# A change to a kernel

A Trainium2 kernel in raw Bass. Each change is traced through the code before it is run; then its result is given, and at the end why.

## The inputs

From the reference program:

~~~python
D_MODEL = 1024
BATCH = 1
SEQ = 1024
DEPTH = 1
CHUNK = 64
Q_BLOCK = 128
EPS = 1e-6
POOL_WIDTH = D_MODEL // 4
POOL_WINDOWS = (2, 4, 8, 16)
POOL_GROUPS = len(POOL_WINDOWS)
POOL_GROUP = POOL_WIDTH // POOL_GROUPS
GLA_WIDTH = D_MODEL // 4
GLA_HEADS = 4
GLA_HEAD_DIM = GLA_WIDTH // GLA_HEADS
GLA_GATE_RANK = 16
GLA_TAU = 16.0
FOX_WIDTH = D_MODEL - POOL_WIDTH - GLA_WIDTH
FOX_HEAD_DIM = 64
FOX_HEADS = FOX_WIDTH // FOX_HEAD_DIM
D_FF = ((-(-8 * D_MODEL // 3)) + 255) // 256 * 256
IN_SIZES = (POOL_WIDTH,
            GLA_WIDTH, GLA_WIDTH, GLA_WIDTH, GLA_WIDTH,
            GLA_GATE_RANK,
            FOX_WIDTH, FOX_WIDTH, FOX_WIDTH,
            FOX_HEADS)
IN_WIDTH = sum(IN_SIZES)
CTX_LEN = 256
GRID_W = 64
N_MIXERS = 3
N_ATTN = (DEPTH + 2) // N_MIXERS
N_FNET = (DEPTH + 1) // N_MIXERS
N_RWKV = DEPTH // N_MIXERS
NORM_EPS = 1e-6
DA_HEADS = 8
DA_HEAD_DIM = D_MODEL // DA_HEADS // 2
ROPE_BASE = 10000.0
SUBLN_EPS = 1e-5
FN_GROUPS = 8
def setup_inputs(seed=0):
    out = dict(first_inputs(seed))
    for name, value in second_inputs(seed + 1).items():
        if name != "x":
            out[name + "_2"] = value
    return out
def setup_inputs(seed=0):
    import zlib
    import numpy as np
    out = dict(_drawn_inputs(seed))
    spreads = {}
    factors = {'ln1': 3.414,
     'b_a': 3.943,
     'gla_gn': 8.0,
     'ln2': 4.226,
     'ln_f': 2.736,
     'ctx_2': 4.021,
     'c_ctx_2': 2.996,
     'norm_gain_2': 8.0,
     'ada_b_2': 3.912,
     'final_gain_2': 7.858,
     'da_lam_q_2': 8.0,
     'da_lam_k_2': 8.0,
     'da_subln_gain_2': 22.206}
    for name, (base, spread) in spreads.items():
        noise = np.random.default_rng([zlib.crc32(name.encode()), seed]).standard_normal(out[name].shape)
        drawn = base * np.exp(spread * noise) if base else spread * noise
        out[name] = jnp.asarray(drawn.astype(out[name].dtype))
    for name, factor in factors.items():
        out[name] = (out[name] * factor).astype(out[name].dtype)
    return out
~~~

## The kernel

This version passes the check below. Parts that the changes do not touch are left out, as marked.

~~~python
import math
from collections import namedtuple
from contextlib import ExitStack
import numpy as np
import concourse.bass as bass
from concourse import mybir
F32 = mybir.dt.float32
F32R = mybir.dt.float32r
U32 = mybir.dt.uint32
ACT = mybir.ActivationFunctionType
ALU = mybir.AluOpType
AX = mybir.AxisListType
P = 128
D = 1024
KT = D // P
SEQ = 1024
# ... lines 17 to 46 left out
def next_place(nc):
    return (nc.sbuf_base + 31) // 32 * 32
# ... lines 49 to 56 left out
        self.wh = self.sb("w_hi", [P, 2, D], F32R)
        at = self.wl_at = nc.sbuf_base
        self.wl = self.sb("w_lo", [P, 2, D], F32R)
        assert nc.sbuf_base - at == 8 * D
        self.wraw = nc.alloc_sbuf_tensor_at("w_whole", [P, 2, D], F32, offset=at)
        self.cols = self.sb("cols_sb", [P, NCOLS], F32)
# ... lines 63 to 68 left out
        self.ps = [self.psum[:, i * 512:(i + 1) * 512] for i in range(8)]
# ... lines 70 to 80 left out
        self.core, self.name, self.stack = core, name, ExitStack()
# ... lines 82 to 90 left out
class Weights:
    def __init__(self, ph, core, bufs, last, pieces, raws=2):
        self.in_place = raws == 0
        self.raw = core.wraw if self.in_place else ph.sb("w_raw", [P, raws, D], F32)
        self.raw_of = [b % max(raws, 1) if raws else b for b in range(2)]
        self.core, self.bufs, self.last, self.pieces = core, bufs, last, pieces
        self.loaded = [ph.sem(f"w_loaded{b}") for b in range(2)]
        self.hi = [ph.sem(f"w_hi{b}") for b in range(2)]
        self.lo = [ph.sem(f"w_lo{b}") for b in range(2)]
        self.piece_done = ph.sem("piece_done")
# ... lines 101 to 104 left out
    def load(self, sync, i, c, src):
# ... lines 106 to 116 left out
        sync.dma_start(self.raw[:, self.raw_of[b], :], src).then_inc(self.loaded[b], 16)
    def wait_free(self, eng, i, c):
        b = self.bufs[c]
        before = [x for x in range(c) if self.bufs[x] == b]
        if before:
            eng.wait_ge(self.piece_done, (i + 1) * self.pieces + self.last[before[-1]] + 1)
        else:
            final = [x for x in range(len(self.bufs)) if self.bufs[x] == b][-1]
            eng.wait_ge(self.piece_done, i * self.pieces + self.last[final] + 1)
    def round_hi(self, act, i, c):
        b = self.bufs[c]
        act.wait_ge(self.loaded[b], self.nth(i, c) * 16 + 16)
        if not self.in_place:
            self.wait_free(act, i, c)
        act.activation(self.core.wh[:, b, :], self.raw[:, self.raw_of[b], :], ACT.Copy).then_inc(self.hi[b], 1)
# ... lines 132 to 134 left out
    def subtract_lo(self, pool, i, c):
        b = self.bufs[c]
        pool.wait_ge(self.hi[b], self.nth(i, c) + 1)
        pool.tensor_tensor(self.core.wl[:, b, :], self.raw[:, self.raw_of[b], :], self.core.wh[:, b, :].bitcast(F32),
                           ALU.subtract).then_inc(self.lo[b], 1)
    def start_pieces(self, pe):
        pe.sem_inc(self.piece_done, self.pieces)
# ... lines 142 to 144 left out
    def contract(self, pe, c, out, hi, lo, at, n, k):
        b = self.bufs[c]
        wh, wl = self.core.wh[:, b, k * P:(k + 1) * P], self.core.wl[:, b, k * P:(k + 1) * P]
        rh, rl = hi[:, k, at:at + n], lo[:, k, at:at + n]
        pe.matmul(out, wh, rh, start=(k == 0), stop=False)
        pe.matmul(out, wh, rl, start=False, stop=False)
        last = pe.matmul(out, wl, rh, start=False, stop=(k == KT - 1))
        if k == KT - 1:
            last.then_inc(self.piece_done, 1)
# ... lines 154 to 192 left out
    def __init__(self, ph, core, y, hi, lo, groups, width, gain, bias=None, first_bank=0, slots=None, tmp=None):
        self.core, self.y, self.hi_t, self.lo_t = core, y, hi, lo
# ... lines 195 to 198 left out
        self.hi = ph.sem("h_hi")
        self.lo = ph.sem("h_lo")
        self.tmp_done = ph.sem("h_tmp") if bias else None
        self.tmp = tmp if tmp is not None else ph.sb("h_tmp", [P, 2, width * P], F32) if bias else None
    def pe(self, pe, g, ks=range(KT)):
# ... lines 204 to 213 left out
    def act(self, act, g, ks=range(KT)):
# ... lines 215 to 220 left out
    def dve(self, dve, g, ks=range(KT)):
# ... lines 222 to 236 left out
class MixerWeights:
    FRONT, FRONT_PIECES, PAIR_PIECES = 9, 18, 6
    SOURCE = (0, 3, 4, 5, 6, 7, 8, 9, 10)
    def __init__(self, ph, core, first_raw):
        self.core = core
        self.loaded = [ph.sem(f"w_loaded{b}") for b in range(2)]
        self.hi = [ph.sem(f"w_hi{b}") for b in range(2)]
        self.lo = [ph.sem(f"w_lo{b}") for b in range(2)]
        self.piece_done = ph.sem("piece_done")
        self.first_raw = first_raw
        self.first_loaded, self.half_hi, self.half_lo = (ph.sem(n) for n in ("w_first_loaded", "w_half_hi", "w_half_lo"))
# ... lines 248 to 257 left out
    def behind(self, j):
        return ((0, 13, self.pool_done(1), 9), (1, 10, self.pool_done(3), 10))[j]
    def done(self, i, p):
        return i * self.PAIR_PIECES + self.FRONT_PIECES + p + 1
    def pool_done(self, m):
        return 4 * self.PAIR_PIECES + self.FRONT_PIECES + m + 1
    def load(self, sync, tile, src):
        b, use, free, _ = tile
        if not (isinstance(free, int) and free == 0):
            sync.wait_ge(self.piece_done, free)
        sync.dma_start(self.core.wraw[:, b, :], src).then_inc(self.loaded[b], 16)
    HALVES = (slice(0, HALF), slice(HALF, D))
# ... lines 270 to 281 stand in the diff
                                              (self.half_lo, self.lo[b])):
            pool.wait_ge(ready, count)
            pool.tensor_tensor(self.core.wl[:, b, cols], self.first_raw[:, cols],
# ... lines 285 to 300 stand in the diff
        w = self.core.wh[:, b, :].rearrange("p (k c) -> p k c", k=KT)
        raw = self.core.wraw[:, b, :].rearrange("p (k c) -> p k c", k=KT)
        return w[:, :, 0:self.GATES], w[:, :, self.GATES:P], raw[:, :, 0:self.GATES]
    def round_gates(self, act, tile):
        b, use = tile[:2]
        hi, _, raw = self.gate_parts(b)
        act.wait_ge(self.loaded[b], use * 16 + 16)
        act.activation(hi, raw, ACT.Copy).then_inc(self.hi[b], 1)
    def subtract_gates(self, pool, tile):
        b, use = tile[:2]
        hi, lo, raw = self.gate_parts(b)
        pool.wait_ge(self.hi[b], use + 1)
        pool.tensor_tensor(lo, raw, hi.bitcast(F32), ALU.subtract).then_inc(self.lo[b], 1)
    def contract_gates(self, pe, tile, out, at, k):
# ... lines 315 to 317 left out
        if k == KT - 1:
            last.then_inc(self.piece_done, 1)
# ... lines 320 to 322 left out
    def contract(self, pe, tile, out, at, k):
        b = tile[0]
        wh, wl = self.core.wh[:, b, k * P:(k + 1) * P], self.core.wl[:, b, k * P:(k + 1) * P]
        rh, rl = self.core.hh[:, k, at:at + HALF], self.core.hl[:, k, at:at + HALF]
        pe.matmul(out, wh, rh, start=(k == 0), stop=False)
        pe.matmul(out, wh, rl, start=False, stop=False)
        last = pe.matmul(out, wl, rh, start=False, stop=(k == KT - 1))
        if k == KT - 1:
            last.then_inc(self.piece_done, 1)
def mixers(core, mix, mix_at, gates):
    nc, d, ps = core.nc, core.d, core.ps
    PAIRS, UNITS = 4, 16
    SLOTS, PIECE_BANK, O_BANK, FIRST_BANKS = 32, 7, 6, (6, 7)
    V_BANKS, FIRST_V_BANKS = (7, 3), (6, 3)
    COUNT = [0, 0, 0, 3, 5, 1, 1, 1, 5, 1, 1, 1, 1, 1, 1, 2, 1, 1, 1, 1, 4, 1, 1, 1, 5, 2, 2, 2, 2, 0, 0, 0]
    FIRST_IN_SLOT = {4: 5, 5: 1, 6: 1, 7: 1, 8: 2}
    assert len(COUNT) == SLOTS and sum(COUNT) == 6 * KT
# ... lines 340 to 352 stand in the diff
    HALVES = 2 * len(RowProjection.PARTLY)
    early_before = lambda t: sum(n for slot, n in EARLY_COUNT.items() if slot < t)
    early_units = {t: [(u // 2, u % 2) for u in range(early_before(t), early_before(t + 1))] for t in EARLY_COUNT}
    early_ends = {t: [a for a, n in us if n == 1] for t, us in early_units.items()}
    assert early_before(SLOTS) == 2 * HALVES and len(EARLY_BANK) == HALVES
    with Phase(core, "fox") as ph, Phase(core, "gla") as pg, Phase(core, "gate") as pa, Phase(core, "in") as pi:
        qk_at = next_place(nc)
        qk = GatedScores(ph)
        next_rows = core.next_rows
        v_at = next_place(nc)
        v = ph.sb("v_hi_lo", [P, 2 * SEQ], F32R)
        v_parts = v[:, :].rearrange("p (t q m) -> p t q m", t=NT, q=4)
# ... lines 365 to 370 stand in the diff
        large_at = next_place(nc)
        pe_l = ph.sb("p_large", [P, 4, SEQ], F32)
        pt_at = next_place(nc)
# ... lines 374 to 388 left out
        over = lambda name, shape, at, dt=F32: nc.alloc_sbuf_tensor_at(name, shape, dt, offset=at)
# ... lines 390 to 406 left out
        part = lambda pr, j: qkvg0[:, j, :] if pr == 0 else (qk1[:, 0, :], qk1[:, 1, :], v1[:, :], g1[:, :])[j]
# ... lines 408 to 423 left out
        ws = MixerWeights(ph, core, mix[:, 0, :])
# ... lines 425 to 427 left out
        s_xp = [ph.sem(f"x_again{t}") for t in range(HALVES // 2)]
        s_early_lo, s_early_mm, s_early_sum, s_early_st = (ph.sem(n) for n in ("early_lo", "early_mm", "early_sum", "early_stored"))
        tr = Transposes(pi, core, y, core.hh, core.hl, 2, 4, lambda k: core.cols[:, C_LN1 + k:C_LN1 + k + 1])
# ... lines 431 to 437 left out
        mean_of = lambda t: [t in ts for ts in MEANS].index(True)
# ... lines 439 to 442 left out
        s_f, s_fact, s_spread = pa.sem("f_step"), pa.sem("f_act"), pa.sem("f_spread")
# ... lines 444 to 449 stand in the diff
        s_om, s_oev, s_sm, s_rs, s_y = (pg.sem(n) for n in ("o_mm", "o_act", "squares_mm", "rstd", "y_step"))
        names = ("parts gates_hi gate_rows k_copied consts_r staged q_hi k_hi q_done k_done v_turned v_hi v_done f_rows "
# ... lines 452 to 462 left out
        half = lambda p: slice((p % 2) * HALF, (p % 2 + 1) * HALF)
# ... lines 464 to 469 left out
        with nc.Block() as block:
            @block.sync
            def _(sync):
# ... lines 473 to 505 left out
                sync.wait_ge(s["v_turned"], 2 * PAIRS)
                sync.wait_ge(ws.hi[1], 10)
                sync.dma_start(second_raw, d["w_o"][RowProjection.EARLY[1], :, :]).then_inc(ws.loaded[1], 16)
                ws.load(sync, ws.behind(0), d["w_o"][RowProjection.EARLY[0], :, :])
                sync.wait_ge(ws.piece_done, ws.pool_done(3))
                for n, t in enumerate(RowProjection.PARTLY):
                    sync.dma_start(x_plus[n], d["x"][t, :, :]).then_inc(s_xp[n], 16)
                sync.wait_ge(s["scored"], PAIRS * UNITS)
                for k in RowProjection.LOADED_BEFORE:
                    sync.dma_start(next_rows[:, k, :], d["w_o"][k, :, :]).then_inc(s["w_o_loaded"], 16)
                for n, t in enumerate(RowProjection.PARTLY):
                    sync.wait_ge(s_early_sum, 2 * n + 2)
                    sync.dma_start(d["x_plus"][t, :, :], x_plus[n]).then_inc(s_early_st, 16)
                sync.wait_ge(s_early_st, 16 * len(RowProjection.PARTLY))
                sync.wait_ge(s["w_o_loaded"], 16 * len(RowProjection.LOADED_BEFORE))
            @block.gpsimd
            def _(pool):
# ... lines 523 to 547 left out
                def body(i, more):
                    for slot in range(SLOTS):
# ... lines 550 to 554 left out
                        if not more and slot == 2:
                            ws.subtract_lo(pool, ws.pool(1))
# ... lines 557 to 567 left out
                            lag_sum(0, slot - 8)
                        if slot == 10:
# ... lines 570 to 576 stand in the diff
                        if slot == 19:
                            lag_sum(1, 0)
# ... lines 579 to 586 left out
                pool.dma_start(core.cols[:, :], d["cols"]).then_inc(s_first, 16)
# ... lines 588 to 609 left out
            def _(act):
# ... lines 611 to 621 left out
                def copy(p):
                    act.wait_ge(ws.piece_done, p + 1)
# ... lines 624 to 634 left out
                def absolute():
                    for n in range(4):
                        act.wait_ge(s_lm, n + 1)
                        act.activation(ab[:, n // 2, half(n)], ps[n][:, :], ACT.Abs,
                                       bias=core.cols[:, C_BA + n // 2:C_BA + n // 2 + 1]).then_inc(s_abs, 1)
# ... lines 640 to 686 left out
                def stage(n, p, bank=PIECE_BANK):
                    act.wait_ge(ws.piece_done, ws.done(n, p))
# ... lines 689 to 719 left out
                def pool_copy(m):
                    act.wait_ge(ws.piece_done, ws.pool_done(m))
                    act.activation(u[:, m // 2, half(m)], ps[PIECE_BANK][:, :], ACT.Copy).then_inc(s_u, 1)
                def pool_scale(m):
                    c = m // 2
                    act.wait_ge(s_pm, m + 1)
                    act.activation(mix[:, c, half(m)], ps[MIX_BANK[m]][:, :], ACT.Copy,
                                   scale=core.cols[:, C_POOL + c:C_POOL + c + 1]).then_inc(s_pscaled, 1)
# ... lines 728 to 736 stand in the diff
                        act.wait_ge(ws.piece_done, ws.pool_done(3))
                        act.activation(core.hh[:, k, tokens], mix[:, k, tokens], ACT.Copy).then_inc(s["feat_hi"], 1)
                def body(i, more):
                    for slot in range(SLOTS):
                        h, j = slot // 16, slot % 16
                        if more and slot in (3, 11):
                            ws.round_hi(act, ws.pair(i + 1, (0, 3, 11).index(slot)))
                        if not more and slot == 2:
                            ws.round_hi(act, ws.pool(1))
                        if not more and slot in POOL_COPY:
                            pool_copy(POOL_COPY.index(slot))
                        if not more and slot in POOL_SCALE:
                            pool_scale(POOL_SCALE.index(slot))
# ... lines 750 to 755 left out
                                piece(i + 1, slot)
                            turned(i, h, 0, 0)
                        if j >= 8:
                            for kt in second_turns[j]:
                                turned(i, h, 1, kt)
                        if not more and slot in ROUND_SLOTS + EARLY_HI + OTHER_HI:
                            early_act(slot)
                        if not more:
                            continue
                        if j != 4:
                            piece(i + 1, slot)
# ... lines 767 to 769 left out
                            k_hi(i + 1, slot - 26)
                        if slot == 30:
# ... lines 772 to 780 stand in the diff
                table_of_roots()
                square(0)
# ... lines 783 to 787 left out
                ws.round_hi(act, ws.front(1))
# ... lines 789 to 835 left out
                ws.round_hi(act, ws.pair(0, 1, first=True))
# ... lines 837 to 841 left out
                ws.round_hi(act, ws.pair(0, 2, first=True))
# ... lines 843 to 846 left out
                k_hi(0, 0)
                k_hi(0, 1)
# ... lines 849 to 858 stand in the diff
                first = Steps(dve, s_step)
                f = Steps(dve, s_f)
# ... lines 861 to 866 left out
                def mean(j):
                    on_act = [t for t in MEANS[j] if t in SQUARES_ACT]
                    if on_act:
                        dve.wait_ge(s_ss, SQUARES_ACT.index(on_act[-1]) + 1)
# ... lines 871 to 953 left out
                def gate_rows(i, h):
                    qk.gates_of_queries(dve, h, gates[:, :], sel[:, 2 * i + h, :]).then_inc(s["f_rows"], 1)
# ... lines 956 to 966 left out
                def early_sums(slot):
                    for a in early_ends.get(slot, ()):
                        dve.wait_ge(s_xp[a // 2], 16)
                        dve.wait_ge(s_early_mm, a + 1)
                        dve.tensor_tensor(x_half(a), ps[EARLY_BANK[a]][:, :], x_half(a), ALU.add).then_inc(s_early_sum, 1)
                def maxes(i, h, qb):
                    dve.wait_ge(s["scored"], i * UNITS + h * 8 + qb + 1)
                    at = score_at(qb)
                    dve.tensor_reduce(nm[:, qb % 2:qb % 2 + 1], core.psum[:, at:at + (qb + 1) * P], AX.X, ALU.max,
                                      negate=True).then_inc(s["maxed"], 1)
                def recip(i, h, qb):
                    dve.wait_ge(s["probs"], i * UNITS + h * 8 + qb + 3)
                    dve.reciprocal(rs[:, qb % 2:qb % 2 + 1], rs[:, qb % 2:qb % 2 + 1]).then_inc(s["recips"], 1)
# ... lines 980 to 985 left out
                def output(i, h, g):
                    dve.wait_ge(s["pv_done"], nth_pt(i, h, g, nkt[g] - 1) + 3)
                    r, rest = slice(h * DH, (h + 1) * DH), slice((1 - h) * DH, (2 - h) * DH)
# ... lines 989 to 992 left out
                def last_output(i):
# ... lines 994 to 999 left out
                    for n in range(2):
                        dve.wait_ge(s["o_rest"], i * 4 + 5 + n)
# ... lines 1002 to 1011 stand in the diff
                            if j:
                                recip(i, h, j - 1)
                        if j == 8:
                            recip(i, h, 7)
# ... lines 1016 to 1034 left out
                            k_lo(i + 1, slot - 26)
                        if slot == 30:
# ... lines 1037 to 1042 stand in the diff
                        last_output(i)
                dve.sem_inc(s["pt_lo"], 2)
# ... lines 1045 to 1116 left out
                    k_lo(0, z)
# ... lines 1118 to 1123 stand in the diff
                pe.sem_inc(s["pt_turned"], 12)
                pe.sem_inc(s["pv_done"], 2)
                def project(a, b):
                    for unit in range(a, b):
# ... lines 1128 to 1130 left out
                        if k == 0:
# ... lines 1132 to 1135 left out
                            elif 3 <= p < ws.FRONT_PIECES + 2:
# ... lines 1137 to 1219 left out
                def contract_pool(m, k):
                    if k == 0:
                        if m == 0:
                            ws.wait_half(pe, PAIRS)
# ... lines 1224 to 1227 left out
                        else:
                            pe.wait_ge(s["v_done"], 2 * PAIRS)
# ... lines 1230 to 1236 left out
                def early_product(a, n):
                    k, t, c = RowProjection.EARLY[n], RowProjection.PARTLY[a // 2], a % 2
                    if a == 0:
                        ws.wait_tile(pe, ws.behind(n))
# ... lines 1241 to 1243 left out
                    elif n == 0:
                        before = [b for b in range(a) if EARLY_BANK[b] == EARLY_BANK[a]]
# ... lines 1246 to 1252 stand in the diff
                    if n == 1:
                        last.then_inc(s_early_mm, 1)
# ... lines 1255 to 1263 left out
                def score(i, h, qb):
                    pe.wait_ge(s["probs"], i * UNITS + h * 8 + qb + (-1 if qb in (2, 3) else 1))
                    if qb == 0:
                        pe.wait_ge(s["pt_lo"], nth_pt(i, h, 0, 0) + 1)
                        pe.wait_ge(s["f_rows"], 2 * i + h + 1)
# ... lines 1269 to 1313 left out
                def body(i, more):
# ... lines 1315 to 1317 left out
                    for slot in range(SLOTS):
# ... lines 1319 to 1321 left out
                        if not more and slot in (17, 19):
                            pe.wait_ge(s_pscaled, (17, 19).index(slot) + 1)
# ... lines 1324 to 1327 left out
                        if not more and slot == 21:
                            pe.wait_ge(s_early_sum, EARLY_BANK.index(5) + 1)
# ... lines 1330 to 1421 left out
class RowProjection:
# ... lines 1423 to 1425 left out
    PARTLY = range(4, NT)
    def __init__(self, ph, core, feat, w_src, raw, wh, wl):
        self.core, self.feat, self.w_src, self.raw, self.wh, self.wl = core, feat, w_src, raw, wh, wl
        self.loaded = [ph.sem(f"row_loaded{k}") for k in range(KT)]
# ... lines 1430 to 1432 left out
    def sync(self, sync):
        for k in self.ORDER:
            if k in self.LOADED_BEFORE:
                sync.sem_inc(self.loaded[k], 16)
            else:
                sync.dma_start(self.raw[:, k, :], self.w_src[k, :, :]).then_inc(self.loaded[k], 16)
    def act(self, act):
        for k in self.ORDER:
            if k in self.LATE:
                act.activation(self.core.hh[:, k, :], self.feat[:, k, :], ACT.Copy).then_inc(self.fhi, 1)
            if k not in self.LOADED_BEFORE:
                act.wait_ge(self.loaded[k], 16)
            act.activation(self.wh[:, k, :], self.raw[:, k, :], ACT.Copy).then_inc(self.whi, 1)
    def row_rest(self, eng, k):
        eng.wait_ge(self.whi, self.ORDER.index(k) + 1)
# ... lines 1448 to 1469 left out
    def wait_row(self, pe, k):
        if k in self.ON_DVE:
            pe.wait_ge(self.wlo_dve, self.ON_DVE.index(k) + 1)
        else:
            pe.wait_ge(self.wlo, self.ON_POOL.index(k) + 1)
    def pe_first(self, pe):
# ... lines 1476 to 1480 left out
        for k in rows:
            self.wait_row(pe, k)
            if k in self.LATE:
                pe.wait_ge(self.flo, self.LATE.index(k) + 1)
# ... lines 1485 to 1498 left out
class ModulatedTurn:
    ON_ACT = (1, 3, 6)
    def __init__(self, ph, core, rows, hi, lo, tmp, gain, bias):
        self.core, self.rows, self.hi_t, self.lo_t, self.tmp, self.gain, self.bias = core, rows, hi, lo, tmp, gain, bias
        self.ready, self.turned, self.hi, self.lo, self.whole_act, self.whole_dve = (
            ph.sem(n) for n in ("t_ready", "t_turned", "t_hi", "t_lo", "t_whole_act", "t_whole_dve"))
# ... lines 1505 to 1525 left out
    def dve(self, dve, g, k):
# ... lines 1527 to 1537 left out
        o = slice(g * HALF, (g + 1) * HALF)
        dve.tensor_tensor(self.lo_t[:, k, o], self.tmp[:, n % 2, :], self.hi_t[:, k, o].bitcast(F32), ALU.subtract)\
           .then_inc(self.lo, 1)
class QuadrantProducts:
    ORDER = ("p1", "p6", "p5", "p7", "p2", "p3", "p4")
    FROM_T = {"p5": 1, "p6": 2, "p7": 3, "p4": 4}
    BANK = {"p1": 0, "p2": 0, "p6": 1, "p7": 2, "p4": 2, "p5": 3, "p3": 3}
    FIRST = ("p1", "p6", "p5", "p7")
# ... lines 1546 to 1552 stand in the diff
        slots = {"p1": (80, 82), "p6": (84, 86), "p5": (88, 90), "p7": (92, 94)}
        hi_at = {q: mix_at + 1024 * a for q, (a, _) in slots.items()}
        lo_at = {q: mix_at + 1024 * b for q, (_, b) in slots.items()}
        for n, q in enumerate(("p2", "p3", "p4")):
# ... lines 1557 to 1559 left out
        self.t_raw = {q: place(f"gu_{q}_whole", [P, HALF], lo_at[q]) for q in ("p5", "p6", "p7")}
        self.t_raw["p4"] = place("gu_p4_whole", [P, HALF], mix_at + 120 * 1024)
        self.silu_first = place("gu_silu_first", [P, HALF], mix_at + 122 * 1024)
        self.raw = place("gu_w_next", [P, 2, D], mix_at + 96 * 1024)
# ... lines 1564 to 1585 left out
    def prepared(self, what):
        return self.PREPARED.index(what) + 1
    def load(self, sync, i):
        if not (isinstance(i, int) and i == 1):
            sync.wait_ge(self.s["lo"], self.nth(i - 1, "p3"))
        for c in range(2):
            sync.dma_start(self.raw[:, c, :], self.core.d["w_gu"][2 * i + c, :, :]).then_inc(self.s["loaded"], 16)
    def store_first(self, sync, i):
        if isinstance(i, int) and i == 0:
            sync.wait_ge(self.s["prepared"], self.prepared("hid1"))
        else:
            sync.wait_ge(self.s["summed"], self.summed(i, "hid1"))
        sync.dma_start(self.hid_dram[i, :, 0:HALF], self.hid[:, 0:HALF]).then_inc(self.s["stored1"], 16)
    def store_second(self, sync, i):
        if isinstance(i, int) and i == 0:
            sync.wait_ge(self.s["prepared"], self.prepared("hid2"))
        else:
            sync.wait_ge(self.s["summed"], self.summed(i, "hid2"))
        sync.dma_start(self.hid_dram[i, :, HALF:SEQ], self.hid[:, HALF:SEQ]).then_inc(self.s["stored2"], 16)
    def sums_of_weights(self, dve, i):
        s = self.s
        dve.wait_ge(s["loaded"], 32 * i)
# ... lines 1608 to 1610 left out
        dve.tensor_tensor(self.t_raw["p7"][:, :], self.b22, self.b12, ALU.subtract).then_inc(s["t"], 1)
# ... lines 1612 to 1615 left out
    def round_w(self, act, i, q):
        if q in self.plain:
            act.wait_ge(self.s["loaded"], 32 * i)
# ... lines 1619 to 1622 left out
        if not (isinstance(i, int) and i == 1):
            act.wait_ge(self.s["done"], self.nth(i - 1, q))
        act.activation(self.w_hi[q][:, :], src, ACT.Copy).then_inc(self.s["hi"], 1)
    def rest_w(self, pool, i, q):
        src = self.plain[q] if q in self.plain else self.t_raw[q][:, :]
        pool.wait_ge(self.s["hi"], self.nth(i, q))
# ... lines 1629 to 1635 stand in the diff
        if q == "p2":
            pe.wait_ge(s["evicted"], self.evicted(i, "p1"))
        if q == "p3":
            pe.wait_ge(s["summed"], self.summed(i, "v"))
        if q == "p4":
            pe.wait_ge(s["summed"], self.summed(i, "c22"))
        if not first:
            if q == "p1":
                pe.wait_ge(s["evicted"], self.evicted(i - 1, "silu1"))
            before = {"p6": "u", "p5": "up1", "p7": "c21"}.get(q)
            if before:
                pe.wait_ge(s["summed"], self.summed(i - 1, before))
        out = self.core.ps[self.BANK[q]][:, :]
# ... lines 1649 to 1656 stand in the diff
        last.then_inc(s["done"], 1)
    def copy_p1(self, act, i):
        act.wait_ge(self.s["done"], self.nth(i, "p1"))
        if not (isinstance(i, int) and i == 1):
            act.wait_ge(self.s["summed"], self.summed(i - 1, "c21"))
        act.activation(self.u[:, :], self.core.ps[0][:, :], ACT.Copy).then_inc(self.s["evicted"], 1)
    def silu_of_first(self, act, i):
        act.wait_ge(self.s["done"], self.nth(i, "p2"))
        if not (isinstance(i, int) and i == 1):
            act.wait_ge(self.s["summed"], self.summed(i - 1, "hid1"))
# ... lines 1667 to 1679 left out
    def add_p7(self, dve, i):
        dve.wait_ge(self.s["summed"], self.summed(i, "v"))
        dve.wait_ge(self.s["done"], self.nth(i, "p7"))
        dve.tensor_tensor(self.v[:, :], self.core.ps[2][:, :], self.v[:, :], ALU.add).then_inc(self.s["summed"], 1)
    def first_half(self, dve, i):
        o = self.hid[:, 0:HALF]
        dve.wait_ge(self.s["stored1"], 16 * i)
        dve.wait_ge(self.s["done"], self.nth(i, "p3"))
# ... lines 1688 to 1701 left out
def second_half(core, ph, pg, pd, mix, mix_at, hid, hid_at):
    nc, d, ps = core.nc, core.d, core.ps
# ... lines 1704 to 1707 left out
    over = lambda name, shape, at, dt=F32: nc.alloc_sbuf_tensor_at(name, shape, dt, offset=at)
# ... lines 1709 to 1726 left out
    raw = over("down_w_raw", [P, 2, D], raw_at)
# ... lines 1728 to 1745 left out
    ws = Weights(pg, core, [0, 1], [1, 3], 4, raws=0)
    hid_dram = nc.dram_tensor("kept_hid", (FT, P, SEQ), F32, kind="Internal").ap()
    qp = QuadrantProducts(pg, core, lambda name, shape, at, dt=F32: over(name, shape, at, dt), mix_at, hid_dram)
    token_rows = lambda t: y[:, t, :].rearrange("p (k n) -> p k n", k=KT)
    whole_of = lambda ts, k: y[:, ts, :].rearrange("p t (k n) -> p t k n", k=KT)[:, :, 4 * k:4 * k + 4, :]
    whole11, whole12, whole21, whole22 = (whole_of(slice(4 * t, 4 * t + 4), k) for t in range(2) for k in range(2))
    by_token_tile = lambda ap: ap.rearrange("p k (t n) -> p t k n", t=4)
    s_whole = pg.sem("h_whole")
    s1, s2, s4 = (by_token_tile(qp.s_raw[q][:, :, :]) for q in ("p5", "p6", "p3"))
    s_cond, s_ada, s_ada_done, s_mods, s_gate_st = (pg.sem(n) for n in ("cond", "ada_loaded", "ada_done", "mods", "gate_stored"))
    S_HI_COND, MODS_DONE, GATE_DONE = 5, 2, 3
    s_cx, s_css, s_cms, s_ct, s_chi, s_clo, s_hc_st, s_hc = (
        pg.sem(f"ctx_{n}") for n in ("loaded", "squares_and_root", "means_and_rows", "turned", "hi", "whole_and_lo", "kept",
# ... lines 1759 to 1763 left out
    loaded = [pd.sem(f"w_loaded{b}") for b in range(2)]
# ... lines 1765 to 1786 left out
    def load_feature(sync, g, n, b):
        sync.dma_start(feat[:, b, :], hid_dram[n, :, g * HALF:(g + 1) * HALF]).then_inc(loaded[b], 16)
    def sync_program(sync):
# ... lines 1790 to 1801 left out
        def tile(i, last=False):
# ... lines 1803 to 1806 left out
            if isinstance(i, int) and i == 1:
                sync.wait_ge(qp.s["prepared"], qp.prepared("s3_lo"))
# ... lines 1809 to 1827 left out
        for b in range(2):
            sync.dma_start(raw[:, b, :], d["w_down"][b, :, :]).then_inc(loaded[b], 16)
        sync.wait_ge(qp.s["lo"], qp.nth(LAST_TILE, "p3"))
# ... lines 1831 to 1836 left out
        for g in range(2):
            def body(i, first, last):
# ... lines 1839 to 1841 left out
                for b in range(2):
                    sync.wait_ge(wlo, g * FT + 2 * i + b + 1)
                    sync.dma_start(raw[:, b, :], d["w_down"][2 * i + b, :, :]).then_inc(loaded[b], 16)
# ... lines 1845 to 1871 left out
    def pool_program(pool):
# ... lines 1873 to 1913 left out
        for g in range(2):
            def body(i, first, last):
                for b in range(2):
                    hi, lo = weights(g, first, last, b)
                    pool.wait_ge(whi, g * FT + 2 * i + b + 1)
                    pool.tensor_tensor(lo, raw[:, b, :], hi.bitcast(F32), ALU.subtract).then_inc(wlo, 1)
# ... lines 1920 to 1926 left out
    def weights(g, first, last, b):
        wh, wl = (last_wh, last_wl) if g and last else (first_wh, first_wl) if first and not g else (core.wh, core.wl)
# ... lines 1929 to 1944 left out
    def act_program(act):
# ... lines 1946 to 1957 left out
        def silu(p):
            act.wait_ge(ws.piece_done, first_done(p))
# ... lines 1960 to 1964 left out
        act.wait_ge(qp.s["prepared"], qp.prepared("s2"))
        round_s("p6", qp.s_raw["p6"][:, :, :])
        act.wait_ge(qp.s["prepared"], qp.prepared("s4"))
# ... lines 1968 to 1971 left out
        act.wait_ge(qp.s["prepared"], qp.prepared("s1"))
        round_s("p5", qp.s_raw["p5"][:, :, :])
        qp.round_w(act, 1, "p7")
        act.wait_ge(ws.piece_done, 8)
        act.activation(by_token_tile(qp.a["p7"][0]), whole11, ACT.Copy).then_inc(qp.s["s_hi"], 1)
# ... lines 1977 to 2021 left out
        def first_hi(act):
            act.wait_ge(s_hc_st, 64)
            act.wait_ge(qp.s["done"], qp.nth(LAST_TILE, "p5"))
            for b in range(2):
                act.wait_ge(loaded[b], 32)
                act.activation(weights(0, True, False, b)[0], raw[:, b, :], ACT.Copy).then_inc(whi, 1)
# ... lines 2028 to 2030 left out
        for g in range(2):
            def body(i, first, last):
                for b in range(2):
# ... lines 2034 to 2036 left out
                    act.wait_ge(loaded[b], (g * (FT // 2) + i) * 32 + 32)
                    if not (g and last):
                        act.wait_ge(mm, n + 1)
                    act.activation(weights(g, first, last, b)[0], raw[:, b, :], ACT.Copy).then_inc(whi, 1)
# ... lines 2041 to 2082 left out
    def dve_program(dve):
# ... lines 2084 to 2112 left out
        def gated(p):
            dve.wait_ge(qp.s["evicted"], p + 1)
            dve.wait_ge(ws.piece_done, first_done(p + 2))
            o = qp.hid[:, p * HALF:(p + 1) * HALF]
            dve.tensor_tensor(o, ps[2 + p][:, :], o, ALU.mult).then_inc(qp.s["prepared"], 1)
# ... lines 2118 to 2121 left out
        def sum_of_tokens(behind, out, a, b, op=ALU.subtract):
            dve.wait_ge(qp.s["prepared"], qp.prepared(behind))
            dve.tensor_tensor(out, a, b, op).then_inc(qp.s["prepared"], 1)
        dve.wait_ge(s_st[NT // 2 - 1], 32)
        dve.wait_ge(tr.lo, KT * NT)
        o = slice((NT - 1) * P, NT * P)
        dve.tensor_tensor(token_rows(NT - 1), core.hh[:, :, o].bitcast(F32), core.hl[:, :, o].bitcast(F32), ALU.add)\
           .then_inc(qp.s["prepared"], 1)
        dve.wait_ge(s_whole, NT + 1)
# ... lines 2131 to 2151 stand in the diff
                qp.gate_of_second(dve, i - 1)
                qp.second_half(dve, i - 1)
                if isinstance(i, int) and i == 2:
# ... lines 2155 to 2161 left out
            if isinstance(i, int) and i in TWICE:
# ... lines 2163 to 2235 left out
    def pe_program(pe):
        ws.start_pieces(pe)
        op.pe_first(pe)
        first, second = range(0, 4), range(4, KT)
# ... lines 2240 to 2268 left out
        def tile(i):
            for q in qp.ORDER:
                if isinstance(i, int) and i == 1:
                    if q == "p1":
                        pe.wait_ge(qp.s["evicted"], 1)
                    if q == "p6":
                        pe.wait_ge(qp.s["evicted"], 2)
                        pe.wait_ge(qp.s["prepared"], qp.prepared("s2_lo"))
# ... lines 2277 to 2287 stand in the diff
        pe.wait_ge(s_cms, CTX_ROWS)
        for k in range(KT):
# ... lines 2290 to 2366 left out
class HeadWeights:
# ... lines 2368 to 2370 left out
    def __init__(self, ph, core):
        self.core = core
        self.loaded = [ph.sem(f"w_loaded{b}") for b in range(2)]
        self.hi = [ph.sem(f"w_hi{b}") for b in range(2)]
        self.lo = [ph.sem(f"w_lo{b}") for b in range(2)]
        self.piece_done = ph.sem("piece_done")
# ... lines 2377 to 2382 left out
    def load(self, sync, h, c, src, before):
        if before is not None:
            sync.wait_ge(self.piece_done, before)
        b = self.BUF[c]
        sync.dma_start(self.core.wraw[:, b, :], src).then_inc(self.loaded[b], 16)
    def round_hi(self, act, h, c):
        b = self.BUF[c]
        act.wait_ge(self.loaded[b], self.nth(h, c) * 16 + 16)
        act.activation(self.core.wh[:, b, :], self.core.wraw[:, b, :], ACT.Copy).then_inc(self.hi[b], 1)
    def subtract_lo(self, pool, h, c):
        b = self.BUF[c]
        pool.wait_ge(self.hi[b], self.nth(h, c) + 1)
        pool.tensor_tensor(self.core.wl[:, b, :], self.core.wraw[:, b, :], self.core.wh[:, b, :].bitcast(F32),
                           ALU.subtract).then_inc(self.lo[b], 1)
# ... lines 2397 to 2399 left out
    def contract(self, pe, c, out, hi, lo, at, n, k, own=None):
        b = self.BUF[c]
        wh, wl = own or (self.core.wh[:, b, :], self.core.wl[:, b, :])
        wh, wl = wh[:, k * P:(k + 1) * P], wl[:, k * P:(k + 1) * P]
        rh, rl = hi[:, k, at:at + n], lo[:, k, at:at + n]
        pe.matmul(out, wh, rh, start=(k == 0), stop=False)
        pe.matmul(out, wh, rl, start=False, stop=False)
        last = pe.matmul(out, wl, rh, start=False, stop=(k == KT - 1))
        if k == KT - 1:
            last.then_inc(self.piece_done, 1)
def differential_attention(core, ph, mix_at, lead):
    nc, d, ps, hc = core.nc, core.d, core.ps, lead.hc
# ... lines 2412 to 2417 left out
    TURN_BANK, O_BANK, SS_BANK, VT_BANK = (7, 6, 5), (0, 3), (4, 7), (4, 2, 6)
# ... lines 2419 to 2435 left out
    if True:
# ... lines 2437 to 2452 left out
        rr = ph.sb("recip", [P, 2, 2], F32)
# ... lines 2454 to 2456 left out
        first_raw = {c: place(f"first_{c}_whole", [P, D], 16 + 8 * m + 4) for m, c in enumerate("kz")}
        ws = HeadWeights(ph, core)
# ... lines 2459 to 2485 left out
        s_first_loaded, s_first_hi, s_first_lo = ({c: ph.sem(f"first_{c}_{n}") for c in "kz"} for n in ("loaded", "hi", "lo"))
# ... lines 2487 to 2513 left out
        with nc.Block() as block:
# ... lines 2515 to 2902 left out
            def _(dve):
# ... lines 2904 to 2934 left out
                def maxes(h, qb, z):
                    dve.wait_ge(s[f"score{z}"], h * 8 + qb + 1)
                    dve.tensor_reduce(nm[:, qb % 2, z:z + 1], core.psum[:, 1536 * z:1536 * z + NKEY], AX.X, ALU.max,
                                      negate=True).then_inc(s[f"max{z}"], 1)
# ... lines 2939 to 3340 left out
        core = Core(nc, ctx, d)
# ... lines 3342 to 3435 left out
~~~

## The check

Each version is built for the chip and then run in the instruction-level simulator with its race detector on. The run must end, and the outputs must be finite and agree with the reference within bounds. A version can fail by a data race, a semaphore race, a deadlock, NaN or inf, wrong values, a read of memory that it has not written, or a refusal by the build. The simulator fills memory that was never written with NaN and refuses most reads of bytes that still belong to an earlier tile. The race detector takes semaphore waits and drains, with what follows from them, as order. Queue order serves between TensorE's matmuls and transposes, except in the row-tile case below; on another engine it does not order a compute instruction's write after an earlier compute instruction's read, whatever the distance. It also counts as data races, when nothing orders them, two engines on one PSUM bank and 32-partition quadrant, reads included; two matmuls from different row tiles of one tiling mode into one bank and quadrant; and two Pool instructions in which different Q7 cores both read or both write the same 16 partitions, the cores being counted from each operand's start partition. A wait on an engine's compute instruction covers its earlier compute instructions. Most reads of SBUF or PSUM bytes last written under another tensor's name are refused, padding included.

## Change 1, to the kernel above

~~~diff
--- before.py
+++ after.py
@@ -270,12 +270,13 @@
     def load_first(self, sync, n, src):
         sync.wait_ge(self.lo[0], 2 * n + 3)
         sync.dma_start(self.first_raw, src).then_inc(self.first_loaded, 16)
-    def round_halves(self, act, n):
+    def round_half(self, act, n, z):
         b, use, free, _ = self.pair(n, 0)
-        act.wait_ge(self.first_loaded, n * 16)
-        act.wait_ge(self.piece_done, free)
-        for cols, signal in zip(self.HALVES, (self.half_hi, self.hi[b])):
-            act.activation(self.core.wh[:, b, cols], self.first_raw[:, cols], ACT.Copy).then_inc(signal, 1)
+        if z == 0:
+            act.wait_ge(self.first_loaded, n * 16)
+            act.wait_ge(self.piece_done, free)
+        cols, signal = self.HALVES[z], (self.half_hi, self.hi[b])[z]
+        act.activation(self.core.wh[:, b, cols], self.first_raw[:, cols], ACT.Copy).then_inc(signal, 1)
     def subtract_halves(self, pool, n):
         b, use = self.pair(n, 0)[:2]
         for cols, ready, count, signal in zip(self.HALVES, (self.half_hi, self.hi[b]), (n, use + 1),
@@ -285,16 +286,14 @@
                                self.core.wh[:, b, cols].bitcast(F32), ALU.subtract).then_inc(signal, 1)
     def wait_half(self, pe, n):
         pe.wait_ge(self.half_lo, n)
-    def round_hi(self, act, tile, raw=None):
+    def round_hi(self, act, tile):
         b, use = tile[:2]
         act.wait_ge(self.loaded[b], tile[3] * 16 + 16)
-        raw = self.core.wraw[:, b, :] if raw is None else raw
-        act.activation(self.core.wh[:, b, :], raw, ACT.Copy).then_inc(self.hi[b], 1)
-    def subtract_lo(self, pool, tile, raw=None):
+        act.activation(self.core.wh[:, b, :], self.core.wraw[:, b, :], ACT.Copy).then_inc(self.hi[b], 1)
+    def subtract_lo(self, pool, tile):
         b, use = tile[:2]
         pool.wait_ge(self.hi[b], use + 1)
-        raw = self.core.wraw[:, b, :] if raw is None else raw
-        pool.tensor_tensor(self.core.wl[:, b, :], raw, self.core.wh[:, b, :].bitcast(F32),
+        pool.tensor_tensor(self.core.wl[:, b, :], self.core.wraw[:, b, :], self.core.wh[:, b, :].bitcast(F32),
                            ALU.subtract).then_inc(self.lo[b], 1)
     GATES = DH
     def gate_parts(self, b):
@@ -340,13 +339,13 @@
     units = [[(u // KT, u % KT) for u in range(sum(COUNT[:t]), sum(COUNT[:t + 1]))] for t in range(SLOTS)]
     ends = {t: p for t in range(SLOTS) for p, k in units[t] if k == KT - 1}
     assert len(ends) == 6
-    POOL_COUNT = {3: 4, 4: 4, 5: 3, 6: 3, 7: 2, 8: 6, 9: 2, 10: 2, 11: 2, 12: 1, 13: 1, 14: 1, 15: 1}
+    POOL_COUNT = {3: 4, 4: 4, 5: 4, 6: 4, 7: 2, 8: 4, 9: 2, 10: 2, 11: 2, 12: 1, 13: 1, 14: 1, 15: 1}
     pool_before = lambda t: sum(n for slot, n in POOL_COUNT.items() if slot < t)
     pool_units = {t: [(u // KT, u % KT) for u in range(pool_before(t), pool_before(t + 1))] for t in POOL_COUNT}
     assert pool_before(SLOTS) == 4 * KT
-    POOL_COPY, POOL_MIX, POOL_SCALE = (5, 8, 10, 15), (13, 15, 30, 31), (14, 16, 31, 32)
+    POOL_COPY, POOL_MIX, POOL_SCALE = (5, 7, 10, 15), (13, 15, 30, 31), (14, 16, 31, 32)
     MIX_BANK, LAST_BANK = (2, 3, 2, 3), 0
-    ROUND_SLOTS, REST_SLOTS, EARLY_HI, EARLY_LO, OTHER_HI = (10, 15), (11, 15), (16, 17), (17, 18), (26, 27)
+    ROUND_SLOTS, REST_SLOTS, EARLY_HI, EARLY_LO, OTHER_HI = (10, 15), (11, 15), (16, 17), (16, 17), (26, 27)
     EARLY_TOKENS, OTHER_TOKENS = slice(HALF, SEQ), slice(0, HALF)
     EARLY_COUNT = {20: 4, 24: 5, 25: 2, 26: 2, 27: 1, 28: 1, 29: 1}
     EARLY_BANK = (7, 5, 7, 1, 7, 1, 7, 1)
@@ -365,6 +364,7 @@
         v_hi_part = lambda j: v_parts[:, 4 * j:4 * j + 4, 0:4:3, :]
         v_lo_part = lambda j: v_parts[:, 4 * j:4 * j + 4, 1:3, :]
         v_of = lambda h, kt: v[:, (2 * kt + h) * P:(2 * kt + h + 1) * P]
+        st_at = next_place(nc)
         st = ph.sb("next_qkv", [P, 3, SEQ], F32)
         small_at = next_place(nc)
         pe_s = ph.sb("p_small", [P, 4, HALF], F32)
@@ -444,6 +444,8 @@
         s_u, s_pool, s_pooled, s_pm, s_pscaled = (
             pa.sem(n) for n in ("u_copied", "pool_step", "pooled", "pool_mm", "pool_scaled"))
         second_raw = st[:, 2, :]
+        second_hi = core.wh[:, 1, :]
+        second_lo = over("wo_second_lo", [P, D], st_at + 8 * SEQ, F32R)[:, :]
         s_state0, s_att0, s_dve = pg.sem("state_zeroed"), pg.sem("att_zeroed"), pg.sem("dve_step")
         s_arg, s_exp, s_prod, s_tm, s_tev = (pg.sem(n) for n in ("exp_args", "exps", "products", "turned", "turned_copied"))
         s_am, s_aev, s_kv, s_st = (pg.sem(n) for n in ("att_mm", "att_masked", "kv_mm", "state_step"))
@@ -570,7 +572,14 @@
                             pooled(0)
                         if slot in REST_SLOTS:
                             n = REST_SLOTS.index(slot)
-                            ws.subtract_lo(pool, ws.behind(n), (None, second_raw)[n])
+                            if n == 0:
+                                ws.subtract_lo(pool, ws.behind(0))
+                            else:
+                                pool.wait_ge(ws.hi[1], 11)
+                                pool.tensor_tensor(second_lo, second_raw, second_hi.bitcast(F32),
+                                                   ALU.subtract).then_inc(s_early_st, 1)
+                                pool.wait_ge(s_early_st, 1)
+                                pool.tensor_copy(core.wl[:, 1, :], second_lo).then_inc(ws.lo[1], 1)
                         if slot in EARLY_LO:
                             n = EARLY_LO.index(slot)
                             feature_lo(n, n, EARLY_TOKENS)
@@ -728,9 +737,12 @@
                 def early_act(slot):
                     if slot in ROUND_SLOTS:
                         n = ROUND_SLOTS.index(slot)
-                        if n == 1:
+                        if n == 0:
+                            ws.round_hi(act, ws.behind(0))
+                        else:
+                            act.wait_ge(ws.loaded[1], 16 * 11)
                             act.wait_ge(ws.piece_done, ws.pool_done(3))
-                        ws.round_hi(act, ws.behind(n), (None, second_raw)[n])
+                            act.activation(second_hi, second_raw, ACT.Copy).then_inc(ws.hi[1], 1)
                     elif slot in EARLY_HI + OTHER_HI:
                         slots, tokens = (EARLY_HI, EARLY_TOKENS) if slot in EARLY_HI else (OTHER_HI, OTHER_TOKENS)
                         k = RowProjection.EARLY[slots.index(slot)]
@@ -772,9 +784,10 @@
                             act.wait_ge(s["pv_done"], nth_pt(i, 1, 1, 3) + 3)
                             v_hi(i + 1, 0, V_BANKS[0])
                     if more:
-                        ws.round_halves(act, i + 2)
+                        ws.round_half(act, i + 2, 0)
                         act.wait_ge(s["pv_done"], nth_pt(i, 1, 1, 7) + 3)
                         v_hi(i + 1, 1, V_BANKS[1])
+                        ws.round_half(act, i + 2, 1)
                     else:
                         pool_scale(POOL_SCALE.index(SLOTS))
                 act.sem_inc(s["probs"], 2)
@@ -849,10 +862,11 @@
                 rstd(1)
                 stage(0, 4, FIRST_BANKS[0])
                 stage(0, 5, FIRST_BANKS[1])
-                ws.round_halves(act, 1)
                 v_hi(0, 0, FIRST_V_BANKS[0])
                 act.wait_ge(s["f_rows"], 1)
                 v_hi(0, 1, FIRST_V_BANKS[1])
+                for z in range(2):
+                    ws.round_half(act, 1, z)
                 pairs(act, body)
             @block.vector
             def _(dve):
@@ -1002,10 +1016,15 @@
                         if n == 0:
                             dve.wait_ge(s["pv_done"], nth_pt(i, 1, 1, 7) + 3)
                         dve.tensor_tensor(out, last[n * DH:(n + 1) * DH, :], out, ALU.add).then_inc(s["o_rest"], 1)
+                def first_maxes(i):
+                    for j in range(4):
+                        maxes(i, 0, j)
+                        if j:
+                            recip(i, 0, j - 1)
                 def body(i, more):
-                    for slot in range(SLOTS):
+                    for slot in range(4, SLOTS):
                         h, j = slot // 16, slot % 16
-                        if slot == 16:
+                        if slot == 20:
                             output(i, 0, 1)
                         if j < 8:
                             maxes(i, h, j)
@@ -1037,6 +1056,7 @@
                             v_lo(i + 1, 0, V_BANKS[0])
                     if more:
                         v_lo(i + 1, 1, V_BANKS[1])
+                        first_maxes(i + 1)
                     if more:
                         output(i, 1, 1)
                     else:
@@ -1118,6 +1138,7 @@
                 gated(1)
                 for j in range(2):
                     v_lo(0, j, FIRST_V_BANKS[j])
+                first_maxes(0)
                 pairs(dve, body)
             @block.tensor
             def _(pe):
@@ -1246,7 +1267,8 @@
                         if before:
                             pe.wait_ge(s_early_sum, before[-1] + 1)
                     f, w = slice(t * P, (t + 1) * P), slice(c * HALF, (c + 1) * HALF)
-                    out, wh, wl = ps[EARLY_BANK[a]][:, :], core.wh[:, n, w], core.wl[:, n, w]
+                    out = ps[EARLY_BANK[a]][:, :]
+                    wh, wl = (second_hi[:, w], core.wl[:, 1, w]) if n else (core.wh[:, 0, w], core.wl[:, 0, w])
                     pe.matmul(out, core.hh[:, k, f], wh, start=(n == 0), stop=False)
                     pe.matmul(out, core.hh[:, k, f], wl, start=False, stop=False)
                     last = pe.matmul(out, core.hl[:, k, f], wh, start=False, stop=(n == 1))
@@ -1546,7 +1568,7 @@
     PARTS = 4
     SUMMED = ("u", "v", "c22", "up1", "hid1", "c21", "hid2")
     EVICTED = ("p1", "silu1", "silu2")
-    PREPARED = ("h7", "s3", "s2", "s4", "s2_lo", "s1", "hid1", "hid2", "s1_lo", "s3_lo_first", "s3_lo", "s4_lo")
+    PREPARED = ("h7", "s3", "s2", "s4", "s2_lo", "s1", "hid1", "s4_lo", "hid2", "s1_lo", "s3_lo")
     def __init__(self, ph, core, place, mix_at, hid_dram):
         self.core, self.hid_dram = core, hid_dram
         at = core.wh_at
@@ -1629,7 +1651,7 @@
         if q not in self.plain:
             pool.wait_ge(self.s["t"], 4 * i)
         pool.tensor_tensor(self.w_lo[q][:, :], src, self.w_hi[q][:, :].bitcast(F32), ALU.subtract).then_inc(self.s["lo"], 1)
-    def product(self, pe, i, q, second=None):
+    def product(self, pe, i, q):
         s = self.s
         pe.wait_ge(s["lo"], self.nth(i, q))
         first = isinstance(i, int) and i == 1
@@ -1649,8 +1671,6 @@
         (ah, al), wh, wl = self.a[q], self.w_hi[q], self.w_lo[q]
         for k in range(self.PARTS):
             o = slice(k * P, (k + 1) * P)
-            if second is not None and k == self.PARTS // 2:
-                pe.wait_ge(s["prepared"], second)
             for m, (w, a) in enumerate(((wh, ah), (wh, al), (wl, ah))):
                 last = pe.matmul(out, w[:, o], a[:, k, :], start=(q in self.FIRST and k == 0 and m == 0),
                                  stop=(k == self.PARTS - 1 and m == 2), skip_group_check=(q not in self.FIRST))
@@ -2131,21 +2151,19 @@
         sum_of_tokens("h7", whole11[:, 2:4], whole11[:, 2:4], whole21[:, 2:4])
         sum_of_tokens("s3", s2, whole22, whole11)
         sum_of_tokens("s2", s4, whole12, s2)
-        def rest_s(q, src, n, ks=slice(0, 4)):
+        def rest_s(q, src, n):
             dve.wait_ge(qp.s["s_hi"], n)
-            lo, hi = (by_token_tile(ap)[:, :, ks] for ap in (qp.a[q][1], qp.a[q][0].bitcast(F32)))
-            dve.tensor_tensor(lo, src[:, :, ks], hi, ALU.subtract)\
+            dve.tensor_tensor(by_token_tile(qp.a[q][1]), src, by_token_tile(qp.a[q][0].bitcast(F32)), ALU.subtract)\
                .then_inc(qp.s["prepared"], 1)
         qp.sums_of_weights(dve, 1)
         dve.wait_ge(qp.s["prepared"], qp.prepared("s4"))
         rest_s("p6", s2, 1)
         sum_of_tokens("h7", s1, whole21, whole22, ALU.add)
         gated(0)
+        rest_s("p3", s4, 2)
         gated(1)
         rest_s("p5", s1, 3)
-        rest_s("p7", whole11, 4, slice(0, 2))
-        rest_s("p7", whole11, 4, slice(2, 4))
-        rest_s("p3", s4, 2)
+        rest_s("p7", whole11, 4)
         def tile(i, between=nothing):
             first, last = (isinstance(i, int) and i == n for n in (1, LAST_TILE))
             if not first:
@@ -2277,11 +2295,10 @@
                     if q == "p5":
                         pe.wait_ge(qp.s["prepared"], qp.prepared("s1_lo"))
                     if q == "p7":
-                        pe.wait_ge(qp.s["prepared"], qp.prepared("s3_lo_first"))
+                        pe.wait_ge(qp.s["prepared"], qp.prepared("s3_lo"))
                     if q == "p3":
                         pe.wait_ge(qp.s["prepared"], qp.prepared("s4_lo"))
-                rows_behind = isinstance(i, int) and i == 1 and q == "p7"
-                qp.product(pe, i, q, qp.prepared("s3_lo") if rows_behind else None)
+                qp.product(pe, i, q)
         tile(1)
         with pe.Fori(2, CTX_AT) as i:
             tile(i)
~~~

### Trace

1. Hunks, in order.
- `round_halves` becomes `round_half(act, n, z)`: `wh[:, 0]`, `half_hi`, `hi[0]`.
- `round_hi` and `subtract_lo` lose `raw`.
- `POOL_COUNT`, `POOL_COPY` and `EARLY_LO` change: bank 7, `s_u`, `feat_hi`.
- `st_at`, `second_hi` and `second_lo` are new names.
- Pool slot 15 subtracts into `second_lo`, increments and waits on `s_early_st`, and copies into `wl[:, 1]`.
- ACT slot 15 is written out by hand.
- ACT's half roundings move around `v_hi`.
- DVE: `first_maxes` is new, the body starts at slot 4, and `output(i, 0, 1)` moves from slot 16 to 20.
- `early_product` names its operands anew.
- `PREPARED` drops from 12 to 11 entries, `product` loses `second`, and the `rest_s` calls are reordered.

2. Half roundings. For z=0 the waits `first_loaded >= n*16` and `piece_done >= free` remain, and z=1 follows on the same ACT queue, so both waits cover it. Signals are `half_hi` for z=0 and `hi[0]` for z=1, as before. Does anything between the two halves need `hi[0]`? In the body, `v_hi(i + 1, 1, ...)` sits between, behind `pv_done` of the current pair's last product. PE needs `half_lo` only for the next pair's weights, and `COUNT[3]` is the first nonzero slot. The printed lines show no cycle. Pool's preamble and its call sites of `subtract_halves` are left out.

3. Calls that used `raw`. `subtract_lo(pool, ws.pool(1))`, `round_hi(act, ws.front(1))` and `round_hi(act, ws.pair(...))` pass no `raw`, and both `behind` calls are rewritten. No printed caller still passes the argument.

4. `POOL_COUNT` sums to 4+4+4+4+2+4+2+2+2+1+1+1+1 = 32 = 4*KT, so the assertion holds. Piece 0 ends in slot 4 (8 units), piece 1 in slot 6 (16), piece 2 in slot 9 (24), piece 3 in slot 15 (32). The copies sit in slots 5, 7, 10 and 15. Piece 2 starts in PE slot 7 and bank 7 needs copy 1, which opens ACT slot 7 and waits for `pool_done(1)`, met in PE slot 6. Piece 1 has the same relation: start in slot 5, copy in slot 5. `lag_sum(0, slot - 8)` comes after both copies of chunk 0. Piece 2 needs pool tile 1, rounded by ACT and subtracted by Pool in slot 2. No cycle appears.

5. `EARLY_LO = (16, 17)`. `feature_lo(0)` in Pool slot 16 follows ACT slot 16's `feat_hi`. That ACT step waits for `pool_done(3)` and comes after `pool_scale(1)`, which needs `s_pm` from PE slot 15. Does it need Pool work of slot 16 or later? Pool's remaining printed task is `lag_sum(1, 0)` in slot 19, for scales at 31 and later. The `hl` write follows `feat_hi`, hence PE's last pool contraction. This closes.

6. Address of `second_lo`. `st` is `[P, 3, SEQ]` F32, so row 2 starts 2*1024*4 = 8192 = `8 * SEQ` bytes in. `st_at` is taken directly before `st` is allocated, as `small_at` is for its tensor. `second_lo` covers 4096 bytes, exactly `second_raw`. The subtraction is in place: one element, one partition, one Q7 core. `second_raw` was filled by DMA under `st`; `second_lo` is written before it is read. The copy is SBUF to SBUF with F32R on both sides, legal on Pool.

7. Waits around it. ACT waits `loaded[1] >= 176`; `behind(1)` gives 10*16+16 = 176. Pool waits `hi[1] >= 11` = use+1. The Pool copy depends on the subtraction through `s_early_st >= 1`, a real completion wait. `wl[:, 1]` was last read by PE before `pool_done(3)`, and `hi[1] >= 11` follows that. `lo[1]` still gains one increment, so `wait_tile` for `behind(1)` keeps its number.

8. `s_early_st` now mixes +1 with four DMA increments of 16. Can a DMA meet Pool's wait for 1? Each store waits for `s_early_sum >= 2n+2`, which follows `s_early_mm`, which follows the n=1 products, which follow `lo[1] >= 11`, raised by the copy after Pool's wait. So Pool's increment and wait precede every store's increment.

9. The end wait is `16 * 4 = 64`, while the total is 65. With whole steps of 16 the values are 1, 17, 33, 49, 65; three stores give 49, so all four are needed. The Trainium skill's DMA page says a DMA semaphore should be dedicated and 0 at first DMA use, and that engines post single increments. On silicon 63 of 64 engine increments would meet this wait, leaving the last piece of `x_plus` uncovered. If the simulator splits a DMA's increment, this is a race. If it adds 16 at completion, the order is intact. This remains the main doubt.

10. Later writers of row 2. `next_rows` loads wait for the final `scored`. Early units in slot 20 are (0,0), (0,1), (1,0), (1,1), so PE takes `lo[1]` before the last scores, which come later than slot 20. `x_plus` loads wait only for `pool_done(3)`; its place is left out, but the earlier version also read `second_raw` after that point.

11. DVE maxima. For pair 0, `first_maxes(0)` does max 0; max 1, recip 0; max 2, recip 1; max 3, recip 2. Slot 4 continues with max 4 and recip 3. `nm[:, 0]` is rewritten by max 2 after recip 0 waited for the probabilities that read it. For a middle pair, `first_maxes(i + 1)` comes after recip 7 of slot 24 and after both `v_lo`, so bank 3 is released before its scores are awaited. The last pair (`more` false) skips it. Increment order on `maxed` and `recips` is unchanged.

12. Could delayed outputs block PE? `output(i, 0, 1)` now follows maxima 0 to 3 of h=1. The first product of that half needs four probability rows, so it belongs at j >= 4, behind score 3; DVE slot 20 opens with the output. `output(i, 1, 1)` after `first_maxes(i + 1)` has the same spacing. PE's slot contents are partly left out, as are DVE statements that might have used slots 0 to 3; nothing printed there is lost.

13. `early_product`: `second_hi[:, w]` is `wh[:, 1, w]`; the operands equal the old ones.

14. `PREPARED`. DVE increments: h7 1, s3 2, s2 3, s4 4, s2_lo 5, s1 6, hid1 7, s4_lo 8, hid2 9, s1_lo 10, s3_lo 11. The new tuple matches. `rest_s("p3", s4, 2)` waits for the second `s_hi`, rounded before s1's. PE's p7 waits for 11 and covers all of the p7 remainder, so dropping `second` is safe. `sync` waits for 11, now the last one.

15. The p3 remainder is written before `gated(1)`, thus before piece 3 is known to be done. Its place is left out; `s_raw["p3"]` was already written before `gated(0)`. If the remainder lies over it, as for the weights, no new bytes are touched early. Nothing printed shows a conflict.

16. Weighing. No certain fault was found. The riskiest new access is Pool's copy of `second_lo`, closed by `pool.wait_ge(s_early_st, 1)`. The remaining doubts are the shared DMA semaphore (data or semaphore race), then a hidden DVE/PE cycle. A pass is the likelier forecast.

Verdict before the run: it passes the check (chance of passing: 64 in 100).

### Result

The version failed with a semaphore race.

~~~text
SemaphoreRace: SP (I-212) waits for semaphore $117 fox_early_stored >= 64, which can be met part-way through SP (I-204) (incremented it to 17), SP (I-206) (incremented it to 33), SP (I-208) (incremented it to 49), SP (I-210) (incremented it to 65): on hardware the wait may pass before all of it has landed.
~~~

## Trying a fix

Step 9 found this: $117 `fox_early_stored` holds Pool's 1 plus four stores' 64, so SP's wait for 64 leaves one increment of I-210, the store reaching 65, uncounted. The wait must count 65; keeping the semaphore adds none, and Pool's wait for 1 still precedes every store.

~~~diff
--- before.py
+++ after.py
@@ -519,5 +519,5 @@
                     sync.wait_ge(s_early_sum, 2 * n + 2)
                     sync.dma_start(d["x_plus"][t, :, :], x_plus[n]).then_inc(s_early_st, 16)
-                sync.wait_ge(s_early_st, 16 * len(RowProjection.PARTLY))
+                sync.wait_ge(s_early_st, 16 * len(RowProjection.PARTLY) + 1)
                 sync.wait_ge(s["w_o_loaded"], 16 * len(RowProjection.LOADED_BEFORE))
             @block.gpsimd
~~~

Pool's 1 and four times 16 make exactly 65, so the wait cannot pass before every part of every store has landed, and it can still be met. Pool's wait for 1 precedes the stores through `ws.lo[1]`, `s_early_mm` and `s_early_sum`. No space or semaphore is added. The remaining risk is a later fault hidden by this stop, chiefly the reordered `rest_s("p3", s4, 2)`, whose place is not printed. A pass is likely. Chance of passing: 83 in 100.

The patched version passed the check.

The pass confirms that counting all 65 closes the race; this cures the fault and keeps the change whole. The cause pins the missing increment on one store: "one increment of I-210". The message also names I-204, I-206 and I-208, and any of the four may be the late one. The patch leaves Pool's increment on the semaphore that the stores raise. That Pool's wait for 1 precedes the stores rests on `ws.wait_tile`, whose body is left out; the pass bears that order out. The patched version was not run on a chip, and no run tested the other hunks alone.

## Why change 1 failed

The deciding rule is the Trainium skill's, on its DMA page: each participating engine's increment lands on its own, and only the full count shows that all data has landed. An increment left out of a wait that counts DMA increments is safe only if ordered after the wait or after those counted; the stores' shares are neither. Before the change only stores raised `s_early_st`, so its wait equalled the total.

A chip is exposed too: SP could pass the wait with part of a store not yet in DRAM. Whether a later reader would then take stale rows was not run.

The trace in hindsight. Step 9 reached the fault and then left it undecided. It wrote "If it adds 16 at completion, the order is intact", and step 16 forecast a pass. The check lists a semaphore race among the failures, and step 9 had itself cited that engines post single increments. Together with the count it had made, that settled the case before the run.

Step 8 was sound but tested only Pool's wait for 1, and does not help the final wait. Step 16 named the Pool copy as the riskiest new access, though it kept the shared semaphore as a doubt; the fault lay in SP's later wait on it. Step 2's "PE needs `half_lo` only for the next pair's weights" is too narrow, since `contract_pool` also waits on it with `ws.wait_half(pe, PAIRS)`; this did not decide the run.

To carry over. When a change adds an increment to a semaphore that DMAs already raise, recompute every later wait on it against the new total. A wait below the full sum is safe only if each increment that it leaves out is ordered after the wait or after the increments that it counts, as for Pool's wait for 1; otherwise a shortfall of even 1 lets it pass with one engine's share of a transfer still outstanding.
